# A change to a kernel

A Trainium2 kernel in raw Bass. Each change is traced through the code before it is run; then its result is given, and at the end why.

## The inputs

From the reference program:

~~~python
D_MODEL = 1024
BATCH = 1
SEQ = 512
DEPTH = 1
HEAD_DIM = 64
D_ATTN = D_MODEL // 2
D_RWKV = D_MODEL - D_ATTN
N_Q_HEADS = D_ATTN // HEAD_DIM
N_KV_HEADS = max(1, N_Q_HEADS // 4)
Q_PER_KV = N_Q_HEADS // N_KV_HEADS
D_KV = N_KV_HEADS * HEAD_DIM
WINDOW = 128
BLOCK = 128
N_BUCKETS = 32
MAX_DISTANCE = 128
N_RWKV_HEADS = D_RWKV // HEAD_DIM
LORA_DECAY = 64
LORA_ICLR = 64
LORA_GATE = 128
RWKV_COLS = 3 * D_RWKV + LORA_DECAY + LORA_ICLR + LORA_GATE
RWKV_SPLITS = (D_RWKV, 2 * D_RWKV, 3 * D_RWKV, 3 * D_RWKV + LORA_DECAY, 3 * D_RWKV + LORA_DECAY + LORA_ICLR)
D_IN = D_ATTN + 2 * D_KV + RWKV_COLS
D_FF = 4 * D_MODEL
CONV_WIDTH = 3
NORM_EPS = 1e-6
GN_EPS = 64e-5
NEG_INF = -1e30
DEPTH_2 = 2
ROT_DIM = HEAD_DIM // 4
ROPE_THETA = 500000.0
Q_BLOCK = 128
EPS = 1e-6
FOX_HEADS = D_MODEL // (2 * HEAD_DIM)
FOX_WIDTH = FOX_HEADS * HEAD_DIM
FOX_FGATE_BIAS = 3.0
DIFF_V_DIM = 2 * HEAD_DIM
DIFF_HEADS = D_MODEL // (2 * DIFF_V_DIM)
DSA_NOPE = HEAD_DIM - ROT_DIM
def setup_inputs(seed=0):
    out = dict(first_inputs(seed))
    for name, value in second_inputs(seed + 1).items():
        if name != "x":
            out[name + "_2"] = value
    return out
def setup_inputs(seed=0):
    import zlib
    import numpy as np
    out = dict(_drawn_inputs(seed))
    spreads = {}
    factors = {'norm_mix_post': 2.691,
     'norm_ffn_pre': 2.943,
     'norm_ffn_post': 3.988,
     'sinks': 4.297,
     'ln_x_g': 3.039,
     'attn_norm_2': 3.798,
     'ffn_norm_2': 4.288,
     'final_norm_2': 2.848,
     'ev_fgate_b_2': 5.496,
     'ev_lambda_q1_2': 3.653,
     'ev_lambda_k1_2': 2.684,
     'ev_subln_2': 7.25,
     'od_kv_norm_2': 8.0,
     'ffn_conv_b_2': 4.213}
    for name, (base, spread) in spreads.items():
        noise = np.random.default_rng([zlib.crc32(name.encode()), seed]).standard_normal(out[name].shape)
        drawn = base * np.exp(spread * noise) if base else spread * noise
        out[name] = __import__('jax').numpy.asarray(drawn.astype(out[name].dtype))
    for name, factor in factors.items():
        out[name] = (out[name] * factor).astype(out[name].dtype)
    return out
~~~

## The kernel

This version passes the check below. Parts that the changes do not touch are left out, as marked.

~~~python
from contextlib import ExitStack, contextmanager
import math
import numpy as np
import concourse.bass as bass
from concourse import mybir
ALU = mybir.AluOpType
ACT = mybir.ActivationFunctionType
AX = mybir.AxisListType
F32 = mybir.dt.float32
F32R = mybir.dt.float32r
P = 128
D = 1024
KD = D // P
S = 512
NT = S // P
HD = 64
NH = 8
# ... lines 18 to 24 left out
BUCKETS, WINDOW = 32, 128
RLEN = 384
EPS = 1e-6
# ... lines 28 to 30 left out
CST = {}
# ... lines 32 to 44 left out
def constants():
    c = np.zeros((P, CST_W), np.float32)
    def put(name, a):
        lo, hi = CST[name]
        c[:a.shape[0], lo:hi] = a
    i = np.arange(P)
    row, col = i[:, None], i[None, :]
# ... lines 52 to 73 left out
    hot = np.zeros((BUCKETS + 1, RLEN), np.float32)
# ... lines 75 to 86 left out
    def by(self, ins):
        ins.then_inc(self.h, 1)
        self.n += 1
        return ins
# ... lines 91 to 100 left out
def _program(nc, a, out, whole):
# ... lines 102 to 106 left out
    def sig(name, kept=False):
        names[0] += 1
        h = clear.pop() if clear and not kept else whole.enter_context(nc.semaphore(f"{name}_{names[0]}"))
        if not kept:
            here.append(h)
        return Signal(h)
# ... lines 113 to 126 left out
    banks = whole.enter_context(nc.psum_tensor("banks", [P, 8, 512], F32))
    bank = [banks[:, i, :] for i in range(8)]
    scratch = nc.dram_tensor("scratch", (NH, RLEN), F32, kind="Internal").ap()
    xT = sb(whole, "xT", [P, KD, S])
    cst = sb(whole, "cst", [P, 3 * P])
    ident, ones, pair = (cst[:, i * P:(i + 1) * P] for i in range(3))
    cosT, sinT = sb(whole, "cosT", [P, S]), sb(whole, "sinT", [P, S])
    NROW = 116
    pcol = sb(whole, "pcol", [P, NROW])
# ... lines 136 to 140 left out
        feed["hi"], feed["lo"] = (sb(feed["scope"], n, [P, KD, S], F32R, "right") for n in ("xhi", "xlo"))
        feed["acc"], feed["rs"] = (sb(feed["scope"], n, [P, S], F32, "right")[:, :] for n in ("acc", "rs"))
    def close_feed():
        feed["scope"].close()
    vec, rows_of = {}, []
# ... lines 146 to 162 left out
    RAW, CUT, AHEAD = 2, 4, 2
    LOADED = RAW + AHEAD
    raw = [sb(whole, f"raw{i}", [P, KD, P]) for i in range(RAW)]
    whi = [sb(whole, f"whi{i}", [P, KD, P], F32R) for i in range(CUT)]
    wlo = [sb(whole, f"wlo{i}", [P, KD, P], F32R) for i in range(CUT)]
    loaded = [sig(f"w_loaded{i}", True) for i in range(RAW)]
    w_hi, w_lo, w_used = (sig(n, True) for n in ("w_hi", "w_lo", "w_used"))
# ... lines 170 to 215 left out
    def load(sp, s):
        if s >= len(plan):
            return
        if s >= RAW:
            sp.wait_ge(w_lo.h, s - RAW + 1)
        for dst, src in plan[s](raw[s % RAW]):
            sp.dma_start(dst, src).then_inc(loaded[s % RAW].h, 16)
# ... lines 223 to 227 left out
    def split_hi(act, s):
        if s >= len(plan):
            return
        act.wait_ge(loaded[s % RAW].h, arrived[s])
        if s >= CUT:
            act.wait_ge(w_used.h, s - CUT + 1)
        n = height[s]
        w_hi.by(act.activation(whi[s % CUT][:, 0:n, :], raw[s % RAW][:, 0:n, :], ACT.Copy))
    def lower(pool, b, c, n):
        return pool.tensor_tensor(wlo[c][:, 0:n, :], raw[b][:, 0:n, :], whi[c][:, 0:n, :].bitcast(F32), ALU.subtract)
    def split_lo(pool, s):
        if s >= len(plan):
            return
        pool.wait_ge(w_hi.h, s + 1)
        w_lo.by(lower(pool, s % RAW, s % CUT, height[s]))
    def three_passes(pe, acc, b, n, hi, lo, first, last, ready=None):
# ... lines 244 to 251 left out
    def cst_dma(sp, dst, name, signal, rows_=P):
        lo, hi = CST[name]
        sp.dma_start(dst, a["cst"][0:rows_, lo:hi]).then_inc(signal.h, 16)
# ... lines 255 to 288 left out
    class Rstd:
# ... lines 290 to 294 left out
        def sums(self, pe, q, tile):
            for t in range(NT):
                x = t * self.n + q
                mm = pe.matmul(bank[self.base][:, x:x + 1], tile[:, t * P:(t + 1) * P], ones[:, 0:1], start=True, stop=True)
            return mm
        def pe(self, pe):
            pe.wait_ge(self.inverted.h, 1)
            for q in range(self.n):
                for t in range(NT):
                    x = t * self.n + q
                    mm = pe.matmul(bank[self.base - q][:, t * P:(t + 1) * P], self.st[:, 2, x:x + 1].broadcast_to([P, P]), ident,
                                   start=True, stop=True)
                mm.then_inc(self.spread.h, 1)
# ... lines 308 to 322 left out
        def pe(self, pe):
            pass
# ... lines 325 to 338 left out
    class Post:
# ... lines 340 to 345 left out
        def pe(self, pe):
            self.first.ready.by(self.first.sums(pe, 0, feed["acc"]))
            self.first.pe(pe)
# ... lines 349 to 363 left out
        def dve(self, dve):
            acc = feed["acc"]
# ... lines 366 to 402 left out
        def pe(self, pe, free, m):
            pass
# ... lines 405 to 419 left out
        def pe(self, pe, x):
            n, self.n = self.n, self.n + 1
            if n == 0:
                pe.wait_ge(self.got.h, 16)
            if n >= 3:
                pe.wait_ge(self.used.h, n - 2)
            pe.matmul(bank[4 + n % 3][:, :], self.sw[:, :], x, start=True, stop=True).then_inc(self.swapped.h, 1)
# ... lines 427 to 436 left out
    def in_turn(pe, s0, tiles_, hi, lo, ready):
        for k in range(KD):
            pe.wait_ge(ready.h, k + 1)
            for m in range(tiles_):
                b = (s0 + m) % CUT
                if k == 0:
                    pe.wait_ge(w_lo.h, s0 + m + 1)
                pe.matmul(bank[m][:, :], whi[b][:, k, :], hi[:, k, :], start=k == 0, stop=False)
                pe.matmul(bank[m][:, :], whi[b][:, k, :], lo[:, k, :], start=False, stop=False)
                mm = pe.matmul(bank[m][:, :], wlo[b][:, k, :], hi[:, k, :], start=False, stop=k == KD - 1)
                if k == KD - 1:
                    mm.then_inc(w_used.h, 1)
    def project(n, dst, lead=None, side=None, post=None, before=None, begun=0):
        s0 = state["s"]
        hi, lo, rs = feed["hi"], feed["lo"], feed["rs"]
# ... lines 452 to 530 left out
    class HeadNorm:
# ... lines 532 to 540 left out
        def pe(self, pe, s0):
            for k in range(KD):
                pe.wait_ge(self.ready.h, k + 1)
                for m in range(self.TILES):
                    b = (s0 + m) % CUT
                    if k == 0:
                        pe.wait_ge(w_lo.h, s0 + m + 1)
                    pe.matmul(bank[m][:, :], whi[b][:, k, :], self.hi[:, k, :], start=k == 0, stop=False)
                    pe.matmul(bank[m][:, :], whi[b][:, k, :], self.lo[:, k, :], start=False, stop=False)
                    mm = pe.matmul(bank[m][:, :], wlo[b][:, k, :], self.hi[:, k, :], start=False, stop=k == KD - 1)
                    if k == KD - 1:
                        mm.then_inc(w_used.h, 1)
                for h in {1: [0], 2: [1], 3: [2, 3]}.get(k, []):
                    self.mean(pe, h)
# ... lines 555 to 575 left out
        def dve(self, dve):
            dve.memset(self.const[:, 0:1], EPS).then_inc(self.set.h, 1)
            dve.memset(self.const[:, 1:2], math.log(self.gain)).then_inc(self.set.h, 1)
            for h in range(4):
                dve.tensor_tensor(self.sq[:, h, :], self.oT[:, 4 + h, :], self.oT[:, 4 + h, :], ALU.mult).then_inc(self.squared.h, 1)
# ... lines 581 to 588 left out
    def begin_next(pe, s, lowered):
        pe.wait_ge(w_lo.h, s + 1)
        three_passes(pe, bank[0][:, :], s % CUT, KD, lambda k: feed["hi"][:, k, :], lambda k: feed["lo"][:, k, :], True, True, lowered)\
            .then_inc(w_used.h, 1)
    def project_out(oT, scale, mixed=None, make_side=None, gain=None):
        s0, n = state["s"], KD
        nk = KD if mixed is None else KD // 2
        to = xT if mixed is None else mixed
        free, moved, uppered, lowered, squared, summed = (sig(x) for x in ("free", "moved", "uppered", "lowered", "squared", "summed"))
        with ExitStack() as ctx:
            hi, lo = sb(ctx, "hi", [P, nk, S], F32R), sb(ctx, "lo", [P, nk, S], F32R)
            sq, acc = sb(ctx, "sq", [P, 2, S]), feed["acc"]
# ... lines 601 to 612 left out
            def _(pe):
                if gain:
                    lead.pe(pe, s0)
                for m in range(lead.TILES if gain else 0, n):
                    s = s0 + m
                    pe.wait_ge(w_lo.h, s + 1)
                    if m >= 4:
                        pe.wait_ge(free.h, m - 3)
                    three_passes(pe, bank[m % 4][:, :], s % CUT, nk, lambda k: hi[:, k, :], lambda k: lo[:, k, :], True, True,
                                 lead.ready if m == 0 else None).then_inc(w_used.h, 1)
# ... lines 623 to 627 left out
            def _(act):
# ... lines 629 to 632 left out
                for m in range(n):
# ... lines 634 to 638 left out
                    if mixed is None:
                        act.activation(feed["hi"][:, m, :], xT[:, m, :], ACT.Identity, scale=col(scale[0], scale[1] + m)).then_inc(uppered.h, 1)
                    act.activation(sq[:, m % 2, :] if m else acc, to[:, m, :], ACT.Square).then_inc(squared.h, 1)
                    side.act(act, m)
            @block.vector
            def _(dve):
# ... lines 645 to 649 left out
                for m in range(n + 1):
                    side.dve_after(dve, chain, m)
                    if m < n:
                        dve.wait_ge(w_used.h, s0 + m + 1)
# ... lines 654 to 656 left out
                        dve.scalar_tensor_tensor(feed["lo"][:, m - 1, :], xT[:, m - 1, :], col(scale[0], scale[1] + m - 1),
                                                 feed["hi"][:, m - 1, :].bitcast(F32), ALU.mult, ALU.subtract).then_inc(lowered.h, 1)
                    if m >= 2:
                        dve.wait_ge(squared.h, m)
                        if m >= 3:
                            dve.wait_ge(summed.h, m - 2)
                        dve.tensor_tensor(acc, acc, sq[:, (m - 1) % 2, :], ALU.add).then_inc(summed.h, 1)
        state["s"] += n
    def ffn(w_up, ff, w_down, conv, first, pairs, parts, func, add, acc_to, make_lead=None, tail=None):
        hi, lo, rs, acc = feed["hi"], feed["lo"], feed["rs"], feed["acc"]
        with ExitStack() as ctx:
# ... lines 668 to 674 left out
            tapped, conved, gated, products, upper, split_ = (sig(n) for n in ("tapped", "conved", "gated", "products", "upper", "split"))
            scaled, uppered, squared, summed = (sig(n) for n in ("scaled", "uppered", "squared", "summed"))
            taken, lowered = sig("taken"), sig("lowered")
# ... lines 678 to 687 left out
            def hi_in_loop(act, s, i, n, turn_):
                act.wait_ge(loaded[s % RAW].h, i * (turn_ // RAW * 16) + arrived[s])
                act.wait_ge(w_used.h, i * turn_ + (s - CUT + 1))
                act.activation(whi[s % CUT][:, 0:n, :], raw[s % RAW][:, 0:n, :], ACT.Copy).then_inc(w_hi.h, 1)
            def lo_in_loop(pool, s, i, n, turn_):
                pool.wait_ge(w_hi.h, i * turn_ + (s + 1))
                lower(pool, s % RAW, s % CUT, n).then_inc(w_lo.h, 1)
# ... lines 695 to 709 left out
            def _(sp):
                def load_turns(s0, turns, turn_, src):
                    with sp.Fori(1, turns) as i:
                        for j in range(turn_):
                            sp.wait_ge(w_lo.h, i * turn_ + (s0 + j - RAW + 1))
# ... lines 715 to 723 left out
            def _(pe):
                def up(i, hold, j0=0, j1=4):
                    for j in range(j0, j1):
                        pe.wait_ge(w_lo.h, i * 4 + (up0 + j + 1))
                        if hold:
                            pe.wait_ge(conved.h, i * 4 + (j - 3))
                        three_passes(pe, bank[j][:, :], (up0 + j) % CUT, KD, lambda k: hi[:, k, :], lambda k: lo[:, k, :], True, True)\
                            .then_inc(w_used.h, 1)
# ... lines 732 to 747 left out
                def down(i, hold):
                    for j, (mt, k0, n) in enumerate(slots):
                        pe.wait_ge(w_lo.h, i * DN + (dn0 + j + 1))
                        if hold and k0 == 0:
                            pe.wait_ge(taken.h, (i - 1) * mts + (mt + 1))
                        if not hold:
                            pe.wait_ge(split_.h, k0 + n)
                        three_passes(pe, bank[4 + mt][:, :], (dn0 + j) % CUT, n, lambda k: ghi[:, k0 + k, :],
                                     lambda k: glo[:, k0 + k, :], k0 == 0, k0 + n == pairs).then_inc(w_used.h, 1)
# ... lines 757 to 762 left out
            def _(act):
                def turn(i, hold, last=False, split=True):
                    for j in range(4):
# ... lines 766 to 770 left out
                        if hold:
                            act.wait_ge(products.h, i * 2 + (j // 2 - 1))
# ... lines 773 to 796 left out
                def follow(m):
                    act.wait_ge(taken.h, m + 1)
                    if tail[0] == "feed":
                        act.activation(hi[:, m, :], xT[:, m, :], ACT.Identity, scale=col(tail[1], tail[2] + m)).then_inc(uppered.h, 1)
                    act.wait_ge(summed.h, m + 1)
                    act.activation(gate[0][:, :], acc_to[:, m, :], ACT.Square).then_inc(squared.h, 1)
# ... lines 803 to 812 left out
                if tail:
                    act.wait_ge(products.h, 2 * ups)
# ... lines 815 to 823 left out
            def _(dve):
# ... lines 825 to 828 left out
                def scale(i, j):
                    dve.wait_ge(w_used.h, i * 4 + (up0 + j + 1))
                    dve.tensor_tensor(bank[j % 4][:, :], bank[j % 4][:, :], rs, ALU.mult).then_inc(scaled.h, 1)
                def turn(i, base, last=False):
                    chain = Chain(dve, dve_chain, base)
                    for j in range(4):
# ... lines 835 to 842 left out
                        if j % 2 == 1:
# ... lines 844 to 846 left out
                            dve.tensor_tensor(gv[q][:, :], gate[q][:, :], cb[j][:, :], ALU.mult).then_inc(products.h, 1)
                            dve.wait_ge(products.h, i * 2 + (q + 1))
# ... lines 849 to 862 left out
                if tail:
                    dve.memset(acc, 0.0).then_inc(summed.h, 1)
                with dve.Fori(0, dns) as i:
                    for j, (mt, k0, n) in enumerate(slots):
                        if k0 + n == pairs:
                            dve.wait_ge(w_used.h, i * DN + (dn0 + j + 1))
                            m = i * mts + mt
                            if add:
                                dve.tensor_tensor(acc_to[:, m, :], bank[4 + mt][:, :], acc_to[:, m, :], ALU.add).then_inc(taken.h, 1)
                            else:
                                dve.tensor_copy(acc_to[:, m, :], bank[4 + mt][:, :]).then_inc(taken.h, 1)
# ... lines 874 to 877 left out
                            if tail:
                                dve.wait_ge(squared.h, m + 1)
                                dve.tensor_tensor(acc, acc, gate[0][:, :], ALU.add).then_inc(summed.h, 1)
# ... lines 881 to 885 left out
    def attend(units, lam=None):
        U = len(units)
        SETS, TURN, COPY, SUM = 2, 3, 4, 5
        scored, ready, barred, exped, inved, scanned, normed, halved, merged, flipped, ptaken, weighed, otaken = (
# ... lines 890 to 912 left out
        with ExitStack() as ctx:
# ... lines 914 to 938 left out
            def _(pe):
                for i in range(U + SUM):
                    if i < U:
                        x, w = units[i], units[i].w
                        if i >= SETS:
                            pe.wait_ge(ready.h, i - SETS + 1)
# ... lines 945 to 973 left out
            def _(dve):
                chain = Chain(dve, dve_chain)
                for i in range(U + SUM):
# ... lines 977 to 998 left out
                    if 0 <= u < U:
                        x, w = units[u], units[u].w
                        if x.sticking:
                            dve.wait_ge(ready.h, u + 1)
# ... lines 1003 to 1019 left out
            def _(act):
                if pairs:
                    act.preload_act_table_set("natural_log_exp_and_others")
                for i in range(U + COPY):
# ... lines 1024 to 1030 left out
                    if i < U:
# ... lines 1032 to 1043 left out
                        else:
                            act.wait_ge(ready.h, i + 1)
# ... lines 1046 to 1049 left out
    def rwkv(r, k, v, zg, aa, kk, decay, oT, attended, f):
        with ExitStack() as ctx:
# ... lines 1052 to 1054 left out
            with ExitStack() as c1:
                s_in, expd, pr, bsum = (sig(n) for n in ("s_in", "expd", "pr", "bsum"))
# ... lines 1057 to 1060 left out
                def _(sp):
                    cst_dma(sp, masks[:, :, :].rearrange("p l n -> p (l n)"), "packed", s_in)
# ... lines 1063 to 1093 left out
            with ExitStack() as c2:
# ... lines 1095 to 1100 left out
                made, took, copied, seeded, uppered, lowered = (
                    sig(n) for n in ("made", "took", "copied", "seeded", "uppered", "lowered"))
                read, u_done, kv_, z_done, produced, rtook, summed, otk, ftaken, decayed = (
                    sig(n) for n in ("read", "u_done", "kv", "z_done", "produced", "rtook", "summed", "otk", "ftaken", "decayed"))
                order = [(kind, t, 0) for kind in ("nt", "p0") for t in range(NT)]
                order += [("turn", x, 0) for x in range(8)]
                for l in range(1, LEVELS):
                    for kind in ("p", "tt", "t") if l < LEVELS - 1 else ("p", "tt"):
                        order += [(kind, t, l) for t in range(NT)]
                order += [(kind, t, 0) for kind in ("ak", "y", "w", "u") for t in range(NT)]
                where = {x: n for n, x in enumerate(order)}
                BY_ACT = ("turn", "t", "y", "w", "u")
# ... lines 1113 to 1119 stand in the diff
                    return slice(q * HALF + hh * C, q * HALF + hh * C + C)
                def of_head(q, hh):
                    return slice((2 * hh + q) * HD, (2 * hh + q + 1) * HD)
                def toks(t, c):
                    return slice(t * P + c * C, t * P + c * C + C)
                def mask(i):
                    return masks[:, i, :].rearrange("p (a b n) -> p a b n", a=1, b=1).broadcast_to([P, 2, 4, C])
# ... lines 1127 to 1130 left out
                def pool_part(pool):
# ... lines 1132 to 1141 left out
                    for c in range(NCH):
                        split_lo(pool, s0 + c + AHEAD)
                block = c2.enter_context(stage(pool_part))
                @block.sync
                def _(sp):
                    for c in range(NCH):
                        load(sp, s0 + LOADED + c)
                @block.tensor
                def _(pe):
                    for n, (kind, t, l) in enumerate(order):
# ... lines 1152 to 1168 left out
                        two = bank[2 * (n % 4)], bank[2 * (n % 4) + 1]
                        if kind == "turn":
# ... lines 1171 to 1173 left out
                            for j in range(2):
                                b = t % 2 * 2 + j
                                for m in range(4):
                                    mm = pe.transpose(two[j][:, m * P:(m + 1) * P], src[:, m, b * P:(b + 1) * P], ident)
                        elif kind in ("nt", "ak"):
                            src = aa if kind == "nt" else k
                            for q, c, hh in CROSSED:
# ... lines 1181 to 1212 left out
                    for ch in range(NCH):
# ... lines 1214 to 1233 left out
                        pe.wait_ge(w_lo.h, s0 + ch + 1)
# ... lines 1235 to 1245 left out
                        half_tile(ch, 1).then_inc(w_used.h, 1)
# ... lines 1247 to 1257 left out
                def _(dve):
                    chain = Chain(dve, dve_chain)
                    dve.memset(z[:, 0, :, :], 0.0).then_inc(z_done.h, 1)
                    for n, (kind, t, l) in enumerate(order):
# ... lines 1262 to 1264 left out
                        acc = both(n % 4)
# ... lines 1266 to 1277 left out
                    for ch in range(NCH):
# ... lines 1279 to 1286 left out
                        if ch < NCH - 1:
                            dve.wait_ge(kv_.h, ch + 1)
                            chain(dve.tensor_tensor(zn[:, :, :], bank[2][:, 0:HALF].rearrange("p (a b) -> p a b", a=4), z[:, ch % 4, :, :], ALU.add))
                            dve.tensor_tensor(z[:, (ch + 1) % 4, :, :], zn[:, :, :],
                                              pc[:, :, ch:ch + 1].broadcast_to([P, 4, HD]), ALU.mult).then_inc(z_done.h, 1)
                @block.scalar
                def _(act):
                    for kk_ in range(4):
                        act.activation(ahi[:, kk_, :], attended[:, kk_, :], ACT.Copy).then_inc(uppered.h, 1)
                    for n, (kind, t, l) in enumerate(order):
# ... lines 1297 to 1309 left out
                        ins.then_inc(copied.h, 1)
                    for ch in range(NCH):
                        t, c = ch // 2, ch % 2
                        split_hi(act, s0 + ch + AHEAD)
                        act.wait_ge(w_used.h, s0 + ch + 1)
# ... lines 1315 to 1319 left out
            with ExitStack() as c5:
                meaned, centred, squared, summed, rooted, gated, got, set_ = (
# ... lines 1322 to 1330 left out
                def _(pe):
                    for m in range(4):
                        pe.matmul(bank[m][:, :], pair, oT[:, m, :], start=True, stop=True).then_inc(meaned.h, 1)
                    for m in range(4):
                        pe.wait_ge(squared.h, m + 1)
# ... lines 1336 to 1340 left out
                def _(act):
                    chain = Chain(act, act_chain)
                    act.preload_act_table_set("natural_log_exp_and_others")
                    for m in range(4):
                        act.wait_ge(centred.h, m + 1)
                        act.activation(sqd[:, m, :], dd[:, m, :], ACT.Square).then_inc(squared.h, 1)
# ... lines 1347 to 1364 left out
    class TableSide(Side):
        CONV, ANGLES = 1, 3
        def __init__(self, ctx):
            self.c1row, self.c2row = sb(ctx, "c1row", [2 * FF1 // P, 4, P]), sb(ctx, "c2row", [2 * FF2 // P, 2, 4, P])
            self.tables = Tables(ctx, cosT, sinT)
            self.s_c, self.packed = sig("s_c"), sig("packed")
# ... lines 1371 to 1376 left out
        def pe(self, pe, free, m):
            n1, n2 = 2 * FF1 // P, 2 * FF2 // P
            if m == self.CONV:
                pe.wait_ge(self.s_c.h, 6 * 16)
                for t in range(4):
                    pe.transpose(bank[6][:, t * n1:(t + 1) * n1], self.c1row[:, t, :], ident[0:n1, 0:n1])
                for l in range(2):
                    for t in range(4):
                        mm = pe.transpose(bank[7][:, (l * 4 + t) * n2:(l * 4 + t + 1) * n2], self.c2row[:, l, t, :], ident[0:n2, 0:n2])
                mm.then_inc(self.packed.h, 1)
# ... lines 1387 to 1389 left out
        def dve_after(self, dve, chain, m):
            n1, n2 = 2 * FF1 // P, 2 * FF2 // P
            if m == self.CONV + 1:
                dve.wait_ge(self.packed.h, 1)
# ... lines 1394 to 1400 left out
    def first_stage(oT, r, k, v, zt, zg, aa, unit_k, decay):
        s0, n, LEAD = state["s"], len(ORDER1), 2
        UNITS, PAIRS, TURNS = 4 * NT, 4, 3
        hi, lo, rs, acc = feed["hi"], feed["lo"], feed["rs"], feed["acc"]
        with ExitStack() as ctx:
            xin = oT.rearrange("p k s -> p (k s)").rearrange("p (t d) -> p t d", t=NT)
            shifted = r[:, :, :].rearrange("p a b -> p (a b)").rearrange("p (h x) -> p h x", h=NH)
            prow, sq = sb(ctx, "prow", [P, P]), sb(ctx, "sq", [P, 2, S])
            table, hot, row = sb(ctx, "table", [BUCKETS + 1, NH]), sb(ctx, "hot", [BUCKETS + 1, RLEN]), sb(ctx, "row", [NH, RLEN])
            flip, bias = sb(ctx, "flip", [P, P]), sb(ctx, "bias", [P, NH, 2 * P])
            sinks, nsinks, keepmix = sb(ctx, "sinks", [P, NH]), sb(ctx, "nsinks", [P, NH]), sb(ctx, "keepmix", [P, 14])
# ... lines 1412 to 1414 left out
            pt = [sb(ctx, f"pt{i}", [P, 2, 2 * P]) for i in range(2)]
            mx = [sb(ctx, f"mx{i}", [P, 3, 2]) for i in range(2)]
            rstd = Rstd(ctx, 1, D, EPS, 3)
            lora, inside, rated = cosT, sinT, vT
            halved, mixin, roots = sb(ctx, "halved", [P, 8]), sb(ctx, "mixin", [P, S]), sb(ctx, "roots", [P, S])
            roots = [roots, mixin]
# ... lines 1421 to 1426 stand in the diff
                sig(x) for x in ("rowed", "copied", "packed", "turned", "taken", "uppered", "ready", "squared", "summed"))
            known, flipped_b, biased, scaled, tapped, moved = (
                sig(x) for x in ("known", "flipped_b", "biased", "scaled", "tapped", "moved"))
            vturned, vtaken, scored, masked, exped, normed, flipped, ptaken, weighed, otaken = (
                sig(x) for x in ("vturned", "vtaken", "scored", "masked", "exped", "normed", "flipped", "ptaken", "weighed", "otaken"))
# ... lines 1432 to 1466 left out
            def pool_part(pool):
                for first, cnt, ap in rows_of[8:]:
                    pool.dma_start(prow[first:first + cnt, :], ap).then_inc(s_p.h, 16)
                def add(kk):
                    pool.wait_ge(squared.h, kk + 1)
# ... lines 1472 to 1484 stand in the diff
            def _(sp):
                x = a["x"][0].rearrange("(t p) d -> p t d", p=P)
# ... lines 1487 to 1501 stand in the diff
                        sp.dma_start(lora[HD:P, :], a["w_iclr_up"][0]).then_inc(s_l.h, 16)
# ... lines 1503 to 1514 stand in the diff
                    if kk >= 4:
                        pe.wait_ge(taken.h, kk - 4 + 2)
# ... lines 1517 to 1533 stand in the diff
                    if m >= TURNS:
# ... lines 1535 to 1542 stand in the diff
                            pe.wait_ge(s_l.h, 48)
                            pe.wait_ge(tanhed.h, 1)
                        else:
                            pe.wait_ge(ratesof.h, m - RANK)
                        pe.matmul(bank[3][:, :], lora[h * HD:(h + 1) * HD, i * P:(i + 1) * P], zt[h * HD:(h + 1) * HD, :],
                                  start=True, stop=True).then_inc(ranked.h, 1)
                    i = key_of(m, KSUM)
                    if i is not None:
# ... lines 1551 to 1555 left out
                        pe.matmul(bank[3][:, :], pair, sq[:, i % 2, :], start=True, stop=True).then_inc(ksummed.h, 1)
# ... lines 1557 to 1567 left out
                    if m == FIRST + 1:
                        pe.wait_ge(moved.h, at_v + 1)
                        pe.wait_ge(masked.h, 2)
                        for t in range(NT):
                            mm = pe.transpose(bank[7][:, t * P:(t + 1) * P], vT[:, t * P:(t + 1) * P], ident)
                        mm.then_inc(vturned.h, 1)
                    for u in turning(m):
# ... lines 1575 to 1579 left out
                        for g in range(2):
                            for j in range(w // P):
                                c0 = 2 * P - w + j * P
                                mm = pe.transpose(bank[6][:, (2 * g + j) * P:(2 * g + j + 1) * P], ex[u % 2][:, g, c0:c0 + P], ident)
                        mm.then_inc(flipped.h, 1)
                    for u in summing(m):
# ... lines 1586 to 1590 left out
                            pe.wait_ge(otaken.h, u)
                        c0 = u % 4 * P
                        for j in range(w // P):
                            for g in range(2):
                                mm = pe.matmul(bank[7][g * HD:(g + 1) * HD, c0:c0 + P], vt[:, lo_ // P + j, g * HD:(g + 1) * HD],
                                               pt[u % 2][:, g, j * P:(j + 1) * P], start=j == 0, stop=j == w // P - 1, skip_group_check=True)
# ... lines 1597 to 1619 stand in the diff
                chain = Chain(act, act_chain)
                act.preload_act_table_set("exp_and_others")
                act.wait_ge(known.h, 1)
                def root(i):
                    act.wait_ge(bounded.h, i + 1)
                    chain(act.activation(roots[i % 2][:, :], roots[i % 2][:, :], ACT.Ln))
                    act.activation(roots[i % 2][:, :], roots[i % 2][:, :], ACT.Exp, scale=-0.5).then_inc(rooted.h, 1)
                for m in range(n):
                    if m >= 2:
                        split_hi(act, s0 + m + AHEAD)
# ... lines 1630 to 1670 left out
                    if i is not None:
# ... lines 1672 to 1676 left out
                        act.activation(sq[:, i % 2, :], unit_k[:, i, :], ACT.Square).then_inc(ksquared.h, 1)
                    if m == UNITS + 1:
                        act.preload_act_table_set("natural_log_exp_and_others")
                    i = key_of(m, KSUM + 1)
                    if i is not None:
                        root(i)
                root(3)
# ... lines 1684 to 1693 stand in the diff
                        dve.tensor_copy(xT[:, kk, :], bank[4 + kk % 4][:, :]).then_inc(taken.h, 1)
                    if kk >= 1:
                        dve.wait_ge(taken.h, kk + 1)
# ... lines 1697 to 1702 stand in the diff
                chain(dve.tensor_scalar(halved[:, :], pcol[:, vec["w0"]:vec["w0"] + 8], 0.5, None, ALU.mult))
                rstd.dve(dve)
                dve.wait_ge(rstd.spread.h, 1)
                dve.tensor_copy(rs, rstd.of()).then_inc(known.h, 1)
                dve.wait_ge(known.h, 1)
# ... lines 1708 to 1711 left out
                for m in range(n):
                    x = bank[m % TURNS]
                    dve.wait_ge(w_used.h, s0 + m + 1)
# ... lines 1715 to 1763 left out
    class EvenSide(Side):
# ... lines 1765 to 1776 left out
        def sp(self, sp):
            sp.dma_start(self.fb[:, :], a["ev_fgate_b_2"].rearrange("o h -> h o")).then_inc(self.got.h, 16)
            for i, n in enumerate(("q1", "q2", "k1", "k2")):
                sp.dma_start(self.ls[:, i, :], a[f"ev_lambda_{n}_2"][0:1, :].broadcast_to([P, HD])).then_inc(self.got.h, 16)
# ... lines 1781 to 1791 left out
        def pe(self, pe, free, m):
            def turn_(dst_bank, srcs):
                for q, src in enumerate(srcs):
                    mm = pe.transpose(dst_bank[:, q * P:(q + 1) * P], src, ident)
                mm.then_inc(self.filled.h, 1)
            if self.PICKS <= m < self.TURNS_A:
                pe.wait_ge(self.made.h, 2)
                for h in (2 * (m - self.PICKS), 2 * (m - self.PICKS) + 1):
                    if h >= 4:
                        pe.wait_ge(self.emptied.h, h - 3)
                    pe.matmul(bank[4 + h % 4][:, :], self.pick[:, h, :], self.w, start=True, stop=True).then_inc(self.filled.h, 1)
            if self.TURNS_A <= m < self.TURNS_A + NT:
                t = m - self.TURNS_A
                pe.wait_ge(free.h, 5)
                pe.wait_ge(self.emptied.h, NH + t - 3)
                turn_(bank[4 + t], [self.av[:, q, t * P:(t + 1) * P] for q in range(4)])
            if self.TURNS_B <= m < self.TURNS_B + NT:
                t = m - self.TURNS_B
                pe.wait_ge(free.h, 17)
                pe.wait_ge(self.emptied.h, NH + NT + t)
                turn_(bank[7], [self.bv[:, q, t * P:(t + 1) * P] for q in range(4)])
            if m in self.rotated:
                pe.wait_ge(free.h, m + 1)
                self.rot.pe(pe, self.rotated[m])
        def dve(self, dve, chain, free):
# ... lines 1817 to 1822 left out
            dve.tensor_scalar(self.af[0:NH, :], self.af[0:NH, :], self.fb[:, 0:1], None, ALU.add).then_inc(self.made.h, 1)
# ... lines 1824 to 1877 left out
        def pe(self, pe, free, m):
            if m in self.tiles:
                pe.wait_ge(free.h, m + 1)
                self.rot.pe(pe, self.tiles[m])
# ... lines 1882 to 1884 left out
    class Indexer(Side):
# ... lines 1886 to 1895 left out
            self.sq = sb(ctx, "sq", [P, S])
# ... lines 1897 to 1922 left out
        def pe(self, pe, free, m):
            if m == 1:
                pe.wait_ge(self.clipped.h, len(self.order))
            if m in self.rotated:
                pe.wait_ge(free.h, m + 1)
                self.rot.pe(pe, self.rotated[m])
            if m == self.ckv_at + 2:
                pe.wait_ge(self.squared.h, 1)
                pe.matmul(bank[7][:, :], ones, self.sq[:, :], start=True, stop=True).then_inc(self.summed.h, 1)
        def act(self, act, m):
            if m == self.ckv_at + 2:
                act.wait_ge(self.scaled.h, self.ckv_at + 1)
                act.activation(self.sq[:, :], self.ckv, ACT.Square).then_inc(self.squared.h, 1)
            if m == 14:
                act.wait_ge(self.meaned.h, 1)
                act.activation(self.sq[:, :], self.part[:, 0, :], ACT.Sqrt).then_inc(self.rooted.h, 1)
# ... lines 1939 to 1992 left out
            sq_, sk_, sv_ = (sb(ctx, n, [P, 4, S]) for n in ("sq", "sk", "sv"))
# ... lines 1994 to 2059 left out
    def final():
        with ExitStack() as ctx:
            res = sb(ctx, "res", [P, 2, NT, 4 * P])
            turned, stored = sig("turned"), sig("stored")
            copied = [sig("copied_act"), sig("copied_dve")]
# ... lines 2065 to 2077 left out
            def _(act):
                rs_.act(act)
                act.wait_ge(rs_.inverted.h, 1)
                for n in range(0, 2 * NT, 2):
                    act.wait_ge(turned.h, n + 1)
                    act.activation(res[:, n // NT, n % NT, :], bank[n][:, :], ACT.Identity, scale=rs_.st[:, 2, n % NT:n % NT + 1]).then_inc(copied[0].h, 1)
            @block.vector
            def _(dve):
                rs_.dve(dve)
                dve.wait_ge(rs_.inverted.h, 1)
                for n in range(1, 2 * NT, 2):
                    dve.wait_ge(turned.h, n + 1)
                    dve.tensor_scalar(res[:, n // NT, n % NT, :], bank[n][:, :], rs_.st[:, 2, n % NT:n % NT + 1], None, ALU.mult)\
                       .then_inc(copied[1].h, 1)
            @block.sync
            def _(sp):
                for n in range(2 * NT):
                    q, t = n // NT, n % NT
                    sp.wait_ge(copied[n % 2].h, n // 2 + 1)
# ... lines 2097 to 2151 left out
~~~

## The check

Each version is built for the chip and then run in the instruction-level simulator with its race detector on. The run must end, and the outputs must be finite and agree with the reference within bounds. A version can fail by a data race, a semaphore race, a deadlock, NaN or inf, wrong values, a read of memory that it has not written, or a refusal by the build. The simulator fills memory that was never written with NaN and refuses most reads of bytes that still belong to an earlier tile. The race detector takes semaphore waits and drains, with what follows from them, as order. Queue order serves between TensorE's matmuls and transposes, except in the row-tile case below; on another engine it does not order a compute instruction's write after an earlier compute instruction's read, whatever the distance. It also counts as data races, when nothing orders them, two engines on one PSUM bank and 32-partition quadrant, reads included; two matmuls from different row tiles of one tiling mode into one bank and quadrant; and two Pool instructions in which different Q7 cores both read or both write the same 16 partitions, the cores being counted from each operand's start partition. A wait on an engine's compute instruction covers its earlier compute instructions. Most reads of SBUF or PSUM bytes last written under another tensor's name are refused, padding included.

## Change 1, to the kernel above

~~~diff
--- before.py
+++ after.py
@@ -1113,7 +1113,7 @@
                 nth = [sum((x[0] in BY_ACT) == (kind in BY_ACT) for x in order[:n]) for n, (kind, *_) in enumerate(order)]
                 def wait_taken(eng, n):
                     eng.wait_ge((copied if order[n][0] in BY_ACT else took).h, nth[n] + 1)
-                CROSSED = [(x, y, hh) for two in (((0, 0), (1, 1)), ((0, 1), (1, 0))) for hh in range(4) for x, y in two]
+                CROSSED = [(x, y, hh) for hh in range(4) for x, y in ((0, 0), (1, 1), (0, 1), (1, 0))]
                 def part(b):
                     return slice(b * C, b * C + C)
                 def at(q, hh):
@@ -1421,6 +1421,7 @@
             s_l, tanhed, ranked, ratesof, scanned, keyed, ksquared, ksummed, bounded, rooted = (
                 sig(x) for x in ("s_l", "tanhed", "ranked", "rates", "scanned", "keyed", "ksquared", "ksummed", "bounded", "rooted"))
             s_p = sig("s_p", True)
+            s_gain, gained, columned = sig("s_gain"), sig("gained"), sig("columned")
             s_x = [sig("s_x0"), sig("s_x1")]
             s_cst, s_q, s_t, s_f, s_row = (sig(x) for x in ("s_cst", "s_q", "s_t", "s_f", "s_row"))
             rowed, copied, packed, turned, taken, uppered, ready, squared, summed = (
@@ -1472,13 +1473,13 @@
                     if kk >= 2:
                         pool.wait_ge(summed.h, kk - 1)
                     pool.tensor_tensor(acc, acc, sq[:, kk % 2, :], ALU.add).then_inc(summed.h, 1)
+                for m in range(LEAD):
+                    split_lo(pool, s0 + m)
                 for kk in range(1, KD):
                     add(kk)
-                    if kk == 3:
-                        split_lo(pool, s0)
-                    if kk == 5:
-                        split_lo(pool, s0 + 1)
-                for m in range(2, n + AHEAD):
+                    if kk == 4:
+                        split_lo(pool, s0 + LEAD)
+                for m in range(LEAD + 1, n + AHEAD):
                     split_lo(pool, s0 + m)
             block = ctx.enter_context(stage(pool_part))
             @block.sync
@@ -1487,15 +1488,15 @@
                 sp.dma_start(cst[:, :], a["cst"][:, 0:3 * P]).then_inc(s_cst.h, 16)
                 for q in range(2):
                     sp.dma_start(xin[:, :, q * 4 * P:(q + 1) * 4 * P], x[:, :, q * 4 * P:(q + 1) * 4 * P]).then_inc(s_x[q].h, 16)
-                for s in range(RAW):
-                    load(sp, s0 + s)
+                    load(sp, s0 + q)
+                cst_dma(sp, flip[:, :], "flip", s_f)
+                sp.dma_start(sinks[:, :], a["sinks"][0:1, :].broadcast_to([P, NH])).then_inc(s_f.h, 16)
                 sp.wait_ge(copied.h, 1)
                 sp.dma_start(scratch[:, :], row[:, :]).then_inc(s_row.h, 16)
-                cst_dma(sp, flip[:, :], "flip", s_f)
-                sp.dma_start(sinks[:, :], a["sinks"][0:1, :].broadcast_to([P, NH])).then_inc(s_f.h, 16)
+                load(sp, s0 + RAW)
                 sp.wait_ge(s_row.h, 16)
                 sp.dma_start(shifted, bass.AP(tensor=scratch.tensor, offset=0, ap=[[1, P], [RLEN, NH], [1, 2 * P]])).then_inc(s_row.h, 16)
-                for m in range(RAW, n + LOADED):
+                for m in range(RAW + 1, n + LOADED):
                     load(sp, s0 + m)
                     if m == RAW + 2:
                         sp.dma_start(lora[0:HD, :], a["w_decay_up"][0]).then_inc(s_l.h, 16)
@@ -1503,12 +1504,9 @@
                         cst_dma(sp, inside[:, :], "inside", s_l)
             @block.tensor
             def _(pe):
-                pe.wait_ge(s_t.h, 48)
-                pe.matmul(bank[3][0:NH, 0:RLEN], table[:, :], hot[:, :], start=True, stop=True).then_inc(rowed.h, 1)
                 pe.wait_ge(s_cst.h, 16)
-                pe.wait_ge(s_q.h, 16 * 8)
-                pe.wait_ge(s_p.h, 16 * (len(rows_of) - 8))
-                pe.transpose(bank[2][:, 0:NROW], prow[0:NROW, :], ident[0:NROW, 0:NROW]).then_inc(packed.h, 1)
+                pe.wait_ge(s_gain.h, 16)
+                pe.transpose(bank[2][:, 0:KD], prow[0:KD, :], ident[0:KD, 0:KD]).then_inc(gained.h, 1)
                 for kk in range(KD):
                     if kk % 4 == 0:
                         pe.wait_ge(s_x[kk // 4].h, 16)
@@ -1517,17 +1515,45 @@
                     for t in range(NT):
                         mm = pe.transpose(bank[4 + kk % 4][:, t * P:(t + 1) * P], xin[:, t, kk * P:(kk + 1) * P], ident)
                     mm.then_inc(turned.h, 1)
-                in_turn(pe, s0, LEAD, hi, lo, ready)
-                pe.wait_ge(copied.h, 1)
-                pe.wait_ge(summed.h, KD - 1)
-                rstd.ready.by(rstd.sums(pe, 0, acc))
+                pe.wait_ge(s_t.h, 48)
+                pe.matmul(bank[3][0:NH, 0:RLEN], table[:, :], hot[:, :], start=True, stop=True).then_inc(rowed.h, 1)
+                pe.wait_ge(s_q.h, 16 * 7)
+                pe.wait_ge(s_p.h, 16 * (len(rows_of) - 8))
+                pe.transpose(bank[3][:, RLEN:RLEN + NROW], prow[0:NROW, :], ident[0:NROW, 0:NROW]).then_inc(packed.h, 1)
+                def products(m, k):
+                    b = (s0 + m) % CUT
+                    pe.matmul(bank[m][:, :], whi[b][:, k, :], hi[:, k, :], start=k == 0, stop=False)
+                    pe.matmul(bank[m][:, :], whi[b][:, k, :], lo[:, k, :], start=False, stop=False)
+                    return pe.matmul(bank[m][:, :], wlo[b][:, k, :], hi[:, k, :], start=False, stop=k == KD - 1)
+                for m in range(LEAD):
+                    pe.wait_ge(w_lo.h, s0 + m + 1)
+                    for k in range(KD // 2):
+                        if m == 0:
+                            pe.wait_ge(ready.h, k + 1)
+                        products(m, k)
+                for k in range(KD // 2, KD):
+                    pe.wait_ge(ready.h, k + 1)
+                    for m in range(LEAD):
+                        mm = products(m, k)
+                        if k == KD - 1:
+                            mm.then_inc(w_used.h, 1)
+                pe.wait_ge(w_lo.h, s0 + LEAD + 1)
+                for k in range(KD):
+                    mm = products(LEAD, k)
+                    if k == KD // 2:
+                        pe.wait_ge(copied.h, 1)
+                        pe.wait_ge(columned.h, 1)
+                        pe.wait_ge(summed.h, KD - 1)
+                        rstd.ready.by(rstd.sums(pe, 0, acc))
+                mm.then_inc(w_used.h, 1)
+                rstd.pe(pe)
                 pe.wait_ge(taken.h, KD + 1)
                 pe.wait_ge(s_row.h, 32)
                 pe.wait_ge(s_f.h, 32)
                 for q in range(4):
                     pe.matmul(bank[4 + q][:, :], flip[:, :], shifted[:, 2 * q:2 * q + 2, :].rearrange("p h x -> p (h x)"),
                               start=True, stop=True).then_inc(flipped_b.h, 1)
-                for m in range(LEAD, n):
+                for m in range(LEAD + 1, n):
                     pe.wait_ge(w_lo.h, s0 + m + 1)
                     if m == 3:
                         pe.wait_ge(known.h, 1)
@@ -1535,8 +1561,6 @@
                         pe.wait_ge(moved.h, m - TURNS + 1)
                     three_passes(pe, bank[m % TURNS][:, :], (s0 + m) % CUT, KD, lambda kk: hi[:, kk, :], lambda kk: lo[:, kk, :], True, True)\
                         .then_inc(w_used.h, 1)
-                    if m == 2:
-                        rstd.pe(pe)
                     i, h = low_rank(m)
                     if i is not None:
                         if m == RANK:
@@ -1597,23 +1621,29 @@
                         mm.then_inc(weighed.h, 1)
             @block.scalar
             def _(act):
+                act.dma_start(prow[0:KD, :], rows_of[0][2]).then_inc(s_gain.h, 16)
                 act.dma_start(table[0:BUCKETS, :], a["rel_bias"]).then_inc(s_t.h, 16)
                 lo_ = CST["ones"][0]
                 act.dma_start(table[BUCKETS:BUCKETS + 1, :], a["cst"][0:1, lo_:lo_ + NH]).then_inc(s_t.h, 16)
                 cst_dma(act, hot[:, :], "onehot", s_t, BUCKETS + 1)
-                for first, cnt, ap in rows_of[:8]:
+                for first, cnt, ap in rows_of[1:8]:
                     act.dma_start(prow[first:first + cnt, :], ap).then_inc(s_q.h, 16)
+                def square(kk):
+                    if kk >= 3:
+                        act.wait_ge(summed.h, kk - 2)
+                    act.activation(sq[:, kk % 2, :] if kk else acc, xT[:, kk, :], ACT.Square).then_inc(squared.h, 1)
                 for kk in range(KD):
                     act.wait_ge(taken.h, kk + 2)
                     act.activation(hi[:, kk, :], xT[:, kk, :], ACT.Identity, scale=col("norm_mix_pre", kk)).then_inc(uppered.h, 1)
-                    if kk >= 3:
-                        act.wait_ge(summed.h, kk - 2)
-                    act.activation(sq[:, kk % 2, :] if kk else acc, xT[:, kk, :], ACT.Square).then_inc(squared.h, 1)
-                    if kk in (2, 4):
-                        split_hi(act, s0 + kk // 2 - 1)
-                split_hi(act, s0 + 2)
+                    if kk in (0, 3, 6):
+                        split_hi(act, s0 + kk // 3)
+                    if kk >= 2:
+                        square(kk - 2)
+                square(KD - 2)
+                square(KD - 1)
+                act.preload_act_table_set("sqrt_and_others")
+                split_hi(act, s0 + 3)
                 rstd.act(act)
-                split_hi(act, s0 + 3)
                 for q in range(4):
                     act.wait_ge(flipped_b.h, q + 1)
                     biased.by(act.activation(bias[:, 2 * q:2 * q + 2, :].rearrange("p h x -> p (h x)"), bank[4 + q][:, :], ACT.Copy))
@@ -1684,10 +1714,8 @@
             @block.vector
             def _(dve):
                 chain = Chain(dve, dve_chain)
-                dve.wait_ge(rowed.h, 1)
-                dve.tensor_scalar(row[:, :], bank[3][0:NH, 0:RLEN], HD ** 0.5, None, ALU.mult).then_inc(copied.h, 1)
-                dve.wait_ge(packed.h, 1)
-                dve.tensor_copy(pcol[:, :], bank[2][:, 0:NROW]).then_inc(taken.h, 1)
+                dve.wait_ge(gained.h, 1)
+                dve.tensor_copy(pcol[:, 0:KD], bank[2][:, 0:KD]).then_inc(taken.h, 1)
                 for kk in range(KD + 1):
                     if kk < KD:
                         dve.wait_ge(turned.h, kk + 1)
@@ -1697,6 +1725,12 @@
                         dve.wait_ge(uppered.h, kk)
                         dve.scalar_tensor_tensor(lo[:, kk - 1, :], xT[:, kk - 1, :], col("norm_mix_pre", kk - 1), hi[:, kk - 1, :].bitcast(F32),
                                                  ALU.mult, ALU.subtract).then_inc(ready.h, 1)
+                    if kk == 5:
+                        dve.wait_ge(rowed.h, 1)
+                        dve.tensor_scalar(row[:, :], bank[3][0:NH, 0:RLEN], HD ** 0.5, None, ALU.mult).then_inc(copied.h, 1)
+                dve.wait_ge(packed.h, 1)
+                dve.tensor_copy(pcol[:, KD:NROW], bank[3][:, RLEN + KD:RLEN + NROW]).then_inc(columned.h, 1)
+                dve.wait_ge(columned.h, 1)
                 dve.tensor_scalar(keepmix[:, :], pcol[:, vec["mix"]:vec["mix"] + 14], -1.0, 1.0, ALU.mult, ALU.add)
                 dve.wait_ge(s_f.h, 32)
                 chain(dve.tensor_scalar(nsinks[:, :], sinks[:, :], -1.0, None, ALU.mult))
~~~

### Trace

1. The hunks, in order.
- H1: `CROSSED` reordered in `rwkv`; it drives the matmuls into `two` for kinds "nt" and "ak".
- H2: new semaphores `s_gain`, `gained`, `columned`.
- H3 (Pool): `split_lo` of s0, s0+1 before the adds, s0+2 at kk=4, the rest from m=3.
- H4 (SP): loads interleaved with `xin`; `flip` and `sinks` earlier; `load(s0+2)` after the scratch write.
- H5 (PE): gain transpose into `bank[2][:, 0:8]`; table matmul into `bank[3][0:8, 0:384]`; full transpose into `bank[3][:, 384:500]`; tiles 0 to 2 through `products`; `rstd.sums` inside tile 2.
- H6 (PE): `rstd.pe` leaves the loop.
- H7 (ACT): `prow[0:8]` on `s_gain`; squares delayed by two; `split_hi` moved.
- H8 (DVE): `pcol` filled in two parts; `row` read from `bank[3]` at kk=5.

2. H1, run by hand. The old order for (x, y, hh): (0,0,0), (1,1,0), (0,0,1), (1,1,1) ... (1,1,3), then (0,1,0), (1,0,0) ... (1,0,3). The new order for hh=0: (0,0), (1,1), (0,1), (1,0), then hh=1 opens with (0,0). The set of 16 triples is unchanged, so no output region is lost.
The loop reads `for q, c, hh in CROSSED`, with `two` holding two banks and `part(b)` giving `slice(b * C, b * C + C)`. `toks(t, c)` splits a 128-token tile into two chunks, so C is 64. The name and the two binary indices suggest one index picks a row tile and one a bank or column tile. Neighbours in the new order: (1,1)→(0,1) share c and differ in q; (0,1)→(1,0) differ in both; (1,0)→(0,0) share c and differ in q. In the old order the only such neighbour is (1,1,3)→(0,1,0), which shares c and differs in q. No neighbour in either order shares q while differing in c.
Does queue order fail across row tiles here? The Trainium skill, "PSUM — Partial Sum Buffer", states that different row tiles may not reach one bank at the same time, while different column tiles may. The matmul lines (1181 to 1212) are left out, so the roles of q and c cannot be fixed. The old order already contains both orderings of pairs at a distance, with no wait visible inside the loop. The printed lines show no fault, and this remains an open risk.

3. H5 against H8, bank 3. PE order: gain transpose, eight `xin` transpose groups, table matmul (`rowed`), waits on `s_q` ≥ 112 and `s_p`, then the transpose writing `bank[3][:, 384:500]` on all 128 partitions (`packed`). The range fits: 384+116 = 500 ≤ 512.
DVE at kk=5: `dve.wait_ge(rowed.h, 1)`, then `dve.tensor_scalar(row[:, :], bank[3][0:NH, 0:RLEN], ...)`, which reads partitions 0 to 7, quadrant 0 of bank 3.
Is this read ordered against the PE transpose into the same bank?
- Read before write needs PE to wait on `copied` or a later DVE increment, directly or through another engine. Between the table matmul and the transpose PE waits only on `s_q` and `s_p`, both DMA semaphores. `pe.wait_ge(copied.h, 1)` stands later, at k=4 of tile 2.
- Write before read needs DVE to have waited on `packed` or a later PE increment. Before the read DVE has waited on `gained`, `turned` ≥ 6, `taken`, `uppered` ≥ 5 and `rowed`. The first, `turned` and `rowed` come from PE instructions earlier than the transpose.
- Through ACT: `uppered` ≥ 5 follows `taken` waits and `split_hi(s0)`, `split_hi(s0+1)`. Those wait on `loaded` and, only for s ≥ 4, on `w_used` of s−3, an earlier slab. Square waits on `summed` come from Pool adds, which follow `w_hi`. None of these passes through `packed`.
- Through the DMAs: the `s_q` copies are issued at the head of the ACT queue and the `s_p` copies at the head of Pool, before any DVE work.
The columns are disjoint (0:384 against 384:500), but both accesses touch bank 3, quadrant 0. The check counts two engines on one bank and quadrant as a data race, and the same Trainium skill page says a different address within the bank and quadrant still collides. In the old code the transpose went to `bank[2]` and the two never met. This is an unordered pair: a data race.

4. Is that point reached without a hang? PE transposes at kk=7 need `taken` ≥ 5, given by the DVE copy at kk=3 (gain copy 1, then kk+2). `rowed` follows, needing `s_t` ≥ 48 from three ACT DMAs. DVE at kk=5 needs `uppered` ≥ 5. ACT at kk=0 runs `split_hi(s0)` on a load with no new wait; kk=3 runs `split_hi(s0+1)`. `square(0..2)` have no wait. ACT reaches `uppered` = 5 at kk=4. DVE therefore arrives at the read.

5. Later progress. ACT kk=5: `square(3)` needs `summed` ≥ 1; Pool finishes `split_lo(s0+1)` after ACT kk=3, and `add(1)` needs `squared` ≥ 2, given at kk=3. ACT kk=6: `uppered` = 7 needs `taken` ≥ 8, the DVE copy at kk=6, after `row`. Then `split_hi(s0+2)` needs `load(s0+2)`, which SP issues after `copied` ≥ 1 and `w_lo` ≥ s0+1; both arrive. Pool `add(4)` needs `squared` ≥ 5, from `square(4)` after that split; `split_lo(s0+2)` follows. `split_hi(s0+3)` needs a load behind the scratch round trip and `w_lo` ≥ s0+2. No cycle appears.

6. Counts. `s_q`: `rows_of[1:8]` is seven DMAs, 112, matching `16 * 7`. `s_gain`: one DMA, 16; the full transpose of `prow[0:116]` is behind that earlier PE wait. `taken` ends at 9 = KD+1. `w_used`: two increments at k=7, one for tile 2, as the loop from m=3 expects. `s_row`: SP waits for 16 before the second DMA, PE waits for 32.

7. Bank 2 reuse. DVE reads `bank[2][:, 0:8]` (`taken` = 1); tile 2 writes bank 2 after `ready` waits on later DVE instructions, which cover that read. `rstd.sums` writes bank 3 behind `copied` and `columned`, so both DVE reads of bank 3 are complete by then. It uses `start=True` on bank 3 only and leaves the open group in bank 2 untouched.

8. `pcol` and `sq`. `col("norm_mix_pre", kk)` is read after `taken` ≥ 2; that it lies in columns 0 to 7 depends on `rows_of[0]`, which is left out. `keepmix` reads `pcol` after `dve.wait_ge(columned.h, 1)`. `square(kk)` overwrites the slot of kk−2 after `summed` ≥ kk−2, the add that read it. Its `xT` read is covered by the later `taken` wait. `acc` from `square(0)` is covered by `squared` ≥ 2.

9. Weighing. The bank 3 pair of step 3 has no semaphore path in either direction on any schedule, lies in `first_stage`, and is met before `rwkv`, where the H1 risk is only possible. No deadlock or build refusal shows ahead of it. The forecast is a data race: the DVE read of `bank[3][0:8, 0:384]` against the PE transpose into `bank[3][:, 384:500]`.

Verdict before the run: it fails with a data race (chance of passing: 6 in 100).

### Result

The version failed with a data race.

~~~text
PsumBankConflict: PSUM bank conflict (core 0): DVE READ(banks) and the earlier PE WRITE(banks) both use PSUM bank 3, partitions 0-31, and nothing orders them: the earlier instruction is PE instruction #35 and engine DVE is only synchronized with PE instructions through #34.
Prior Instruction I-165 :  PE Matmult wait:S[s_p_79]>=144 out=[dt.float32@banks_set+1920:[[4096, 128], [1, 116]]] in=[dt.float32@cst_2_set:[[384, 116], [1, 116]], dt.float32@prow_38_set:[[128, 116], [1, 128]]] start_tensor_calc=True stop_tensor_calc=True is_transpose=True tile_size=(128, 128) tile_position=(0, 0)  update:S[packed_92]++1
Current Instruction I-1377 : DVE TensorScalarPtr wait:S[rowed_90]>=1 out=[dt.float32@row_42_set:[[384, 8], [1, 384]]] in=[dt.float32@banks_set+1536:[[4096, 8], [1, 384]], 8] op0=AluOpType.mult reverse0=False op1=AluOpType.bypass reverse1=False apply_transpose=False is_tensor_scalar_addr=False is_scalar_tensor_tensor=False is_tensor_tensor_scan=False negate_second_output=False  update:S[copied_91]++1
~~~

## Trying a fix

Step 3 found this fault: PE #35 is the transpose that updates `packed_92` at `banks_set+1920` (column 384), and the DVE read is at `banks_set+1536`, waiting on `rowed_90`, which covers PE only through #34. A `copied` wait before the transpose supplies the missing order.

~~~diff
--- before.py
+++ after.py
@@ -1518,4 +1518,5 @@
                 pe.wait_ge(s_t.h, 48)
                 pe.matmul(bank[3][0:NH, 0:RLEN], table[:, :], hot[:, :], start=True, stop=True).then_inc(rowed.h, 1)
+                pe.wait_ge(copied.h, 1)
                 pe.wait_ge(s_q.h, 16 * 7)
                 pe.wait_ge(s_p.h, 16 * (len(rows_of) - 8))
~~~

The transpose now follows the DVE read, and `packed` already orders the later read. The wait closes no cycle: `copied` needs `rowed`, `turned` at 6 and `uppered` at 5, all reachable from earlier PE work and loads without waits on later PE instructions. The `CROSSED` reorder could hide a second fault, but it adds no pair of writes that the passing order lacked. Left-out lines of `Rstd` and `rwkv` leave some risk. Chance of passing: 87 in 100.

The patched version passed the check.

The run confirms that the bank 3 order was enough for the check, and that no fault hid behind it there; the patched version was not run on a chip. It cures the fault. It gives up an overlap: PE now holds the full transpose, and the first products of tile 0 behind it, until DVE has read bank 3 into `row` at kk=5. The `copied` wait inside tile 2 is now redundant. Another place to mend is `bank[2]`, unused from the gain copy until tile 2, with `columned` awaited before that tile. The forecast's word on `CROSSED` rests on left-out matmul lines.

## Why change 1 failed

The deciding rule comes from the check and from the Trainium skill, "PSUM — Partial Sum Buffer": two engines collide per bank and quadrant, whatever the columns. In the earlier passing kernel the same read was safe because the transpose went to `bank[2]`. By that page a chip is harmed whenever the two accesses overlap: status 1004, and likely wrong values in `row` (not run).

The trace in hindsight. Step 3 decided it: the pair that it named is the one reported, and it found no wait path through `copied` or `packed`.

Step 2 left the `CROSSED` reorder open because its matmuls are left out. The patched version keeps that reorder, so the simulator accepts it; a chip is not run. Step 7 took bank 3 for `rstd.sums` from the last argument of `Rstd(ctx, 1, D, EPS, 3)`, whose constructor is left out. Step 8 rested on the unseen `rows_of[0]` and `col`; the patched version keeps those reads unchanged, which closes that doubt for the check.

To carry over. Disjoint columns give no protection, and a wait on an earlier PE instruction does not cover the next one.
